# A change to a kernel

A Trainium2 kernel in raw Bass for eight cores. Each change is traced through the code before it is run; then its result is given, and at the end why.

## The inputs

From the reference program:

~~~python
D_MODEL = 2048
BATCH = 4
SEQ = 2048
DEPTH = 1
DEC_BATCH = 128
DEC_SEQ = 4
PAST_LEN = 16384
MIX_WIDTH = D_MODEL
C_CONV = MIX_WIDTH // 2
C_POOL = MIX_WIDTH - C_CONV
CONV_HEADS = 8
CONV_HEAD_DIM = C_CONV // CONV_HEADS
CONV_WIDTH = 31
POOL_WINDOWS = (2, 4, 8, 16)
N_POOL_GROUPS = len(POOL_WINDOWS)
POOL_GROUP = C_POOL // N_POOL_GROUPS
MAX_WINDOW = max(POOL_WINDOWS)
D_FF = 4 * D_MODEL
N_META = 16
EPS = 1e-6
def setup_inputs(seed: int = 0) -> dict:
    key = jax.random.key(seed)
    ks = jax.random.split(key, 20)
    f32 = jnp.float32
    n = lambda k, s, sc: jax.random.normal(k, s, f32) * sc
    return {
        "x_prompt": n(ks[0], (BATCH, SEQ, D_MODEL), 1.0),
        "x_sample": n(ks[1], (DEC_BATCH, DEC_SEQ, D_MODEL), 1.0),
        "state_conv": n(ks[2], (DEPTH, DEC_BATCH, CONV_WIDTH - 1, C_CONV), 0.5),
        "state_pool": n(ks[3], (DEPTH, DEC_BATCH, MAX_WINDOW - 1, C_POOL), 1.0),
        "meta_tokens": n(ks[4], (N_META, D_MODEL), 1.0),
        "norm_mix_g": 1.0 + n(ks[5], (DEPTH, D_MODEL), 0.02),
        "w_in": n(ks[6], (DEPTH, D_MODEL, 2 * C_CONV + C_POOL), D_MODEL ** -0.5),
        "w_dw": n(ks[7], (DEPTH, CONV_WIDTH, C_CONV), CONV_WIDTH ** -0.5),
        "b_dw": n(ks[8], (DEPTH, C_CONV), 0.02),
        "conv_ln_g": 1.0 + n(ks[9], (DEPTH, C_CONV), 0.02),
        "conv_ln_b": n(ks[10], (DEPTH, C_CONV), 0.02),
        "w_pool": n(ks[11], (DEPTH, N_POOL_GROUPS, POOL_GROUP, POOL_GROUP), POOL_GROUP ** -0.5),
        "pool_scale": 1.0 + n(ks[12], (DEPTH, C_POOL), 0.1),
        "w_out": n(ks[13], (DEPTH, C_CONV + C_POOL, D_MODEL), (C_CONV + C_POOL) ** -0.5),
        "norm_ffn_g": 1.0 + n(ks[14], (DEPTH, D_MODEL), 0.02),
        "w_up": n(ks[15], (DEPTH, D_MODEL, D_FF), D_MODEL ** -0.5),
        "w_down": n(ks[16], (DEPTH, D_FF, D_MODEL), D_FF ** -0.5),
        "final_norm_g": 1.0 + n(ks[17], (D_MODEL,), 0.02),
    }
~~~

## The kernel

This version passes the check below. Parts that the changes do not touch are left out, as marked.

~~~python
import contextlib
import numpy as np
import concourse.bass as bass
import concourse.mybir as mybir
from concourse.bass_utils import run_bass_kernel_spmd
F32 = mybir.dt.float32
BF16 = mybir.dt.bfloat16
AF = mybir.ActivationFunctionType
ALU = mybir.AluOpType
D = 2048
NPR = 1024
NH = 30
NS = 64
NSEQ = 16
PC = NH + NPR
NCOL = PC + NS
NTOK = NPR + NS
CC = 1024
DFF = 8192
EPS = 1e-6
WINDOWS = (2, 4, 8, 16)
UW = 1608
RW = 1600
XW = PC + NSEQ * 19
NR = 9
ARENA_BYTES = 212800
def bc(ap, dims):
    return bass.AP(ap.tensor, ap.offset, [list(ap.ap[0])] + [list(d) for d in dims])
TB = [(0, 512), (512, 512), (1024, 94)]
TBK = [(0, 512), (512, 512), (1024, 64)]
NG, GF = 4, 16
CA, CB0, CC0 = (512, 576), (0, 384), (384, 128)
NLATE = 7
FIRST = [("g", 0), ("a", 0), ("g", 1), ("a", 1), ("g", 2)]
MAIN = [("x", 7), ("x", 6), ("cv", 0), ("g", 3), ("ln", 0), ("a", 3), ("cv", 1), ("x", 5), ("ln", 1), ("pm", 3), ("g", 4),
        ("cv", 2), ("a", 4), ("ln", 2), ("x", 4), ("cv", 3), ("g", 5), ("ln", 3), ("pm", 2), ("a", 5), ("cv", 4), ("g", 6),
        ("ln", 4), ("a", 6), ("cv", 5), ("x", 3), ("ln", 5), ("g", 7), ("cv", 6), ("a", 7), ("ln", 6), ("x", 2), ("x", 1),
        ("x", 0), ("cv", 7), ("pm", 1), ("pm", 0), ("ln", 7)]
CHUNKS = FIRST + [("a", 2)] + [it for it in MAIN if it[0] in "gax"]
MIXED = [("a", 2, 0), ("g", 0, 2), ("a", 2, 1), ("a", 0, 2), ("g", 1, 2), ("a", 1, 2), ("g", 2, 2), ("a", 2, 2)]
ROW = {"a": 0, "g": CC, "x": 2 * CC}
GATE_ORDER = [(j, tb) for tb in range(3) for j in range(3)] + [(j, tb) for j in range(3, 8) for tb in range(3)]
def build():
    nc = bass.Bass("TRN2", target_bir_lowering=False)
    dr = lambda n, s, k="ExternalInput": nc.dram_tensor(n, s, F32, kind=k).ap()
    xs0_d = dr("xs0", [8, 128, 1024])
    xs1_d = dr("xs1", [8, 128, 1024])
    xs2_d = dr("xs2", [128, 16 * 94])
    xr_d = dr("xr", [4, 128, 4 * NTOK])
# ... lines 50 to 67 left out
    with contextlib.ExitStack() as st:
        arena = st.enter_context(nc.sbuf_tensor("arena", [128, ARENA_BYTES // 4], F32))
        psum = st.enter_context(nc.psum_tensor("psum", [128, 8, 512], F32))
        sem = lambda n: st.enter_context(nc.semaphore(n))
        def view(off, dtype, nelem):
            nb = nelem * (4 if dtype == F32 else 2)
            assert off % 4 == 0 and nb % 4 == 0 and off + nb <= ARENA_BYTES, (off, nb)
            v = arena[:, off // 4:(off + nb) // 4]
            return v if dtype == F32 else v.bitcast(dtype)
        cur = [0]
        def alloc(nbytes):
            o = cur[0]
            cur[0] += (nbytes + 31) // 32 * 32
            return o
# ... lines 82 to 101 left out
        GV = view(o_gv, F32, 48).rearrange("p (k c) -> p k c", k=3)
        PRM = view(o_prm, F32, 32).rearrange("p (j k) -> p j k", j=8)
        TAP = view(o_tap, F32, 256).rearrange("p (j k) -> p j k", j=8)
        I32 = view(o_i32, F32, 32)
        EPSC = view(o_eps, F32, 1)
        WP = view(o_wp, BF16, 2048).rearrange("p (g k d) -> p g k d", g=4, k=2)
        RSB = view(o_rs, F32, NCOL)
        UFP = view(o_ufp, F32, 752).rearrange("p (j t) -> p j t", j=8)
        XFP = view(o_xfp, F32, 752).rearrange("p (j t) -> p j t", j=8)
        RING = [view(o_ring + s * 4096, BF16, D) for s in range(NR)]
        W16 = [r.rearrange("p (c e) -> p c e", c=16) for r in RING]
        WL = [view(o_ht + i * 4096, BF16, D) for i in range(NLATE)]
        WL16 = [r.rearrange("p (c e) -> p c e", c=16) for r in WL]
        HT = view(o_ht, BF16, 16 * NCOL).rearrange("p (c t) -> p c t", c=16)
        H2T = view(o_ht, BF16, 16 * NTOK).rearrange("p (c t) -> p c t", c=16)
        HC = view(o_hc, BF16, 16 * NTOK).rearrange("p (c t) -> p c t", c=16)
        AT = view(o_hc, BF16, 16 * NTOK).rearrange("p (c t) -> p c t", c=16)
# ... lines 119 to 121 left out
        SQA = [view(o_z + 6016 + s * 2048, F32, 512) for s in range(4)]
        SQ2 = view(o_z + 6016 + 8192, F32, 16 * 94)
        ACCA = view(o_z + 6016 + 8192 + 6016, F32, NCOL)
        XB = [view(o_p + s * XW * 4, F32, XW) for s in range(2)]
        SAB = [view(o_p + (2 + s) * XW * 4, F32, XW) for s in range(2)]
        PD = [view(o_p + 4 * XW * 4 + s * XW * 2, BF16, XW) for s in range(4)]
        U = [view(o_u + s * UW * 2, BF16, UW) for s in range(3)]
        R = [view(o_z + q * RW * 2, BF16, RW) for q in range(4)]
        C32 = [view(o_c32 + s * NTOK * 4, F32, NTOK) for s in range(2)]
        V = view(o_v, F32, NTOK)
        CB = view(o_cb, BF16, NTOK)
        CSQ = view(o_cb + NTOK * 2, BF16, NTOK)
        WT = [view(o_wt + s * 2048, BF16, 1024).rearrange("p (q k m) -> p q k m", q=4, k=8) for s in range(2)]
        SIG = [view(o_sig + s * NCOL * 4, F32, NCOL) for s in range(2)]
        X1 = [view(o_p + d * NTOK * 4, F32, NTOK) for d in range(8)] + [view(o_z + d * NTOK * 4, F32, NTOK) for d in range(8)]
        X1Q = [view(o_p, F32, 4 * NTOK), view(o_p + 16 * NTOK, F32, 4 * NTOK), view(o_z, F32, 4 * NTOK), view(o_z + 16 * NTOK, F32, 4 * NTOK)]
        RR = [view(o_z + 8 * NTOK * 4 + s * 2048, F32, 512) for s in range(3)]
        SQL = [view(o_z + 8 * NTOK * 4 + s * 2304, F32, 576) for s in range(2)]
        ACC = view(o_z + 8 * NTOK * 4 + 3 * 2048, F32, NTOK)
        ACC4 = ACC[:, 512:1024]
        def bank(b, n=512):
            return psum[:, b, 0:n]
        units, RANK = {}, {}
        reader_of, count = [], {"act": 0, "dve": 0}
        def unit(name, engine):
            units[name] = len(reader_of)
            count[engine] += 1
            reader_of.append((engine, count[engine]))
            RANK[name] = count[engine]
        for kind, j in FIRST[:2]:
            unit((kind, j, 0), "dve")
        unit(("ss", 0, 0), "act")
        for kind, j in FIRST[2:]:
            unit((kind, j, 0), "dve")
        for kind, j in FIRST:
# ... lines 157 to 161 left out
        for kind, j in MAIN:
# ... lines 163 to 173 left out
        WO_ORDER = [(d, tb) for d in range(14) for tb in range(3)] + [(d, tb) for tb in range(3) for d in (14, 15)]
        for d, tb in WO_ORDER:
# ... lines 176 to 198 left out
        def done(name):
            return units[name] + 1
        LAST = [done((kind, j, 2)) for kind, j in CHUNKS]
# ... lines 202 to 206 left out
        BLK_WO, BLK_UP = 24, 40
        GI = {jt: n + 1 for n, jt in enumerate(GATE_ORDER)}
        RSI = {}
# ... lines 210 to 213 left out
        s_unit = sem("unit_done")
        s_read = {"act": sem("act_read_bank"), "dve": sem("dve_read_bank")}
        s_w = [sem("w_in%d" % i) for i in range(NR)]
        s_wl = [sem("w_late_in%d" % i) for i in range(NLATE)]
        s_x0 = [sem("x0_in%d" % i) for i in range(8)]
        s_x1 = [sem("x1_in%d" % i) for i in range(8)]
        s_x2 = sem("x2_in")
        s_gv, s_par, s_wp = sem("gv_in"), sem("par_in"), sem("wp_in")
        s_hist = [sem("hist_in%d" % i) for i in range(3)]
        s_xh = [sem("xhist_in%d" % i) for i in range(2)]
        s_xr = [sem("xr_in%d" % i) for i in range(4)]
        s_r = sem("r_in")
        s_const = sem("const_ready")
        s_sq, s_acc = sem("square"), sem("sum_step")
        s_hta, s_htd = sem("ht_act"), sem("ht_dve")
        s_ln0, s_rs = sem("ln_of_ss"), sem("rs_ready")
        s_sig, s_sgr = sem("sigmoid"), sem("sig_rs")
        s_u, s_xb, s_pstep, s_pool = sem("u_done"), sem("xb_done"), sem("pool_step"), sem("pool_done")
        s_wt, s_cb, s_m2 = sem("wt_ready"), sem("cb_ready"), sem("mu_sq")
        s_lv, s_rstd, s_z, s_sg, s_ct = sem("ln_v"), sem("rstd"), sem("z_ready"), sem("silu_gate"), sem("ct_ready")
# ... lines 234 to 236 left out
        def sync_program():
# ... lines 238 to 248 left out
            def load_xhist(k):
                if k == 0:
                    eng.wait_ge(s_acc, 34)
                    eng.wait_ge(s_hta, 16)
                if k >= 2:
                    eng.wait_ge(s_pool, k - 1)
                eng.dma_start(out=XB[k % 2][:, PC:XW], in_=xph_d[7 - k]).then_inc(s_xh[k % 2], 16)
            def load_r(j):
                eng.wait_ge(s_read["dve"], max(RANK[("a", j, tb)] for tb in range(3)))
                eng.wait_ge(s_u, j + 1)
                if j >= 1:
                    eng.wait_ge(s_unit, done(("cv", j - 1, 2)))
                for q in range(4):
                    for s in range(4):
                        eng.dma_start(out=R[q][32 * s:32 * s + 32, :],
                                      in_=U[j % 3][32 * q:32 * q + 32, 2 * s:2 * s + RW]).then_inc(s_r, 16)
            load_xhist(0)
            load_xhist(1)
            load_r(0)
            for kind, j in MAIN:
                if kind == "cv" and j < 7:
                    load_r(j + 1)
                if kind == "x" and 7 - j + 1 >= 2 and j > 0:
                    load_xhist(7 - j + 1)
            eng.wait_ge(s_pool, 8)
            eng.dma_start(out=X1Q[0], in_=xr_d[0]).then_inc(s_xr[0], 16)
            eng.wait_ge(s_unit, done(("pm", 0, 1, 2)))
            eng.wait_ge(s_r, 256 * 8)
            eng.dma_start(out=X1Q[1], in_=xr_d[1]).then_inc(s_xr[1], 16)
            eng.wait_ge(s_ct, 8)
            eng.dma_start(out=X1Q[2], in_=xr_d[2]).then_inc(s_xr[2], 16)
            eng.dma_start(out=X1Q[3], in_=xr_d[3]).then_inc(s_xr[3], 16)
            eng.wait_ge(s_unit, done(("wo", 15, 2)))
            eng.dma_start(out=uo_d, in_=UFP.rearrange("p j t -> p (j t)")).then_inc(s_out, 16)
            eng.dma_start(out=xo_d, in_=XFP.rearrange("p j t -> p (j t)")).then_inc(s_out, 16)
            eng.dma_start(out=nch_d, in_=sc_d[:, 4:30, :]).then_inc(s_copy, 16)
            eng.dma_start(out=nph_d, in_=sp_d[:, 4:15, :]).then_inc(s_copy, 16)
            n_out = 2
            for k, (c0, n) in enumerate((CA, CB0)):
                for d in range(0, 16, 2):
                    eng.wait_ge(s_y, 16 * k + d + 2)
# ... lines 290 to 300 left out
        def gpsimd_program():
            eng = nc.gpsimd
            def load_w(b):
                if b < BLK_WO:
                    kind, j = CHUNKS[b]
                    src = win_d[b]
                elif b < BLK_UP:
                    src = wout_d[b - BLK_WO]
                else:
                    g, i = divmod(b - BLK_UP, 32)
                    src = wup_d[16 * g + i] if i < 16 else wdn_d[16 * g + i - 16]
                if b >= NR:
                    eng.wait_ge(s_unit, LAST[b - NR])
                eng.dma_start(out=RING[b % NR], in_=src).then_inc(s_w[b % NR], 16)
            def load_hist(j):
                if j >= 3:
                    eng.wait_ge(s_r, 256 * (j - 2))
                eng.dma_start(out=U[j % 3][:, PC:PC + NSEQ * 34], in_=uch_d[j]).then_inc(s_hist[j % 3], 16)
            def sig_times_rs(j, tb):
                c0, n = TB[tb]
                eng.wait_ge(s_sig, GI[(j, tb)])
                eng.tensor_tensor(out=SIG[j % 2][:, c0:c0 + n], in0=SIG[j % 2][:, c0:c0 + n], in1=RSB[:, c0:c0 + n], op=ALU.mult
                                  ).then_inc(s_sgr, 1)
            load_w(0)
            eng.memset(onesf, 1.0).then_inc(s_const, 1)
            eng.memset(onesb, 1.0 / 128.0).then_inc(s_const, 1)
# ... lines 327 to 359 left out
            for b in range(NR + n, 168 - NLATE):
                load_w(b)
            eng.wait_ge(s_unit, done(("up", NG - 1, GF - 1, 2)))
            for i in range(NLATE):
                eng.dma_start(out=WL[i], in_=wdn_d[64 - NLATE + i]).then_inc(s_wl[i], 16)
        def tensor_program():
            eng = nc.tensor
            def begin(name):
                n = units[name]
                if n >= 8:
                    engine, rank = reader_of[n - 8]
                    eng.wait_ge(s_read[engine], rank)
                return n % 8
            def weights(b):
                eng.wait_ge(s_w[b % NR], 16 * (b // NR + 1))
                return b % NR
            def proj(name, slot, tb):
                c0, n = TB[tb]
                b = begin(name)
                for c in range(16):
                    ins = eng.matmul(bank(b, n), W16[slot][:, c, :], HT[:, c, c0:c0 + n], start=(c == 0), stop=(c == 15))
                ins.then_inc(s_unit, 1)
            def sum_squares(k, tb, src, steps):
                c0, n = (TBK if k else TB)[tb]
                b = begin(("ss", k, tb))
                eng.wait_ge(s_acc, steps)
                eng.matmul(bank(b, n), onesf, src[:, c0:c0 + n], start=True, stop=True).then_inc(s_unit, 1)
            eng.wait_ge(s_const, 6)
            slot = weights(0)
            b = begin((FIRST[0][0], FIRST[0][1], 0))
            for c in range(16):
# ... lines 391 to 394 left out
                ins = eng.matmul(bank(b), W16[slot][:, c, :], HT[:, c, 0:512], start=(c == 0), stop=(c == 15))
            ins.then_inc(s_unit, 1)
            for n in range(1, 5):
                kind, j = FIRST[n]
# ... lines 399 to 401 left out
            for c in range(16):
# ... lines 403 to 406 left out
                for n in range(5):
# ... lines 408 to 410 left out
                    if c == 15:
                        ins.then_inc(s_unit, 1)
            sum_squares(0, 1, ACCA, 34)
            sum_squares(0, 2, ACCA, 34)
            slot = weights(5)
            for name in MIXED:
                proj(name, CHUNKS.index(name[:2]), name[2])
            def conv(j):
                eng.wait_ge(s_wt, j + 1)
                eng.wait_ge(s_r, 256 * (j + 1))
                for tb, (c0, n) in enumerate(TBK):
                    b = begin(("cv", j, tb))
                    for k in range(8):
                        o = c0 + 8 * (k // 2) + k % 2
                        for q in range(4):
                            dst = psum[32 * q:32 * q + 32, b, 0:n]
                            if tb < 2:
                                rhs = R[q][:, o:o + n]
                            else:
                                dst = dst.rearrange("p (s t) -> p s t", s=NSEQ)
                                rhs = bc(R[q][:, PC - 1024 + o:], [[34, NSEQ], [1, 4]])
                            ins = eng.matmul(dst, WT[j % 2][:, q, k, :], rhs, start=(k == 0), stop=(k == 7))
                    ins.then_inc(s_unit, 1)
            def layer_norm(j):
                eng.wait_ge(s_cb, 6 * j + 6)
                for tb, (c0, n) in enumerate(TBK):
                    b = begin(("mu", j, tb))
                    eng.matmul(bank(b, n), onesb, CB[:, c0:c0 + n], start=True, stop=True).then_inc(s_unit, 1)
                    b = begin(("e2", j, tb))
                    eng.matmul(bank(b, n), onesb, CSQ[:, c0:c0 + n], start=True, stop=True).then_inc(s_unit, 1)
            def pool_mm(gi):
                eng.wait_ge(s_wp, 16)
                eng.wait_ge(s_pool, 8 - 2 * gi)
                for tb, (c0, n) in enumerate(TBK):
                    for oc in range(2):
                        b = begin(("pm", gi, oc, tb))
                        for kc in range(2):
                            src = PD[(7 - 2 * gi - kc) % 4]
                            if tb < 2:
                                out, rhs = bank(b, n), src[:, NH + c0:NH + c0 + n]
                            else:
                                out = bank(b, n).rearrange("p (s t) -> p s t", s=NSEQ)
                                rhs = bc(src[:, PC + 15:], [[19, NSEQ], [1, 4]])
                            ins = eng.matmul(out, WP[:, gi, kc, oc * 128:(oc + 1) * 128], rhs, start=(kc == 0), stop=(kc == 1))
                        ins.then_inc(s_unit, 1)
            n = 6
            for kind, j in MAIN:
                if kind in "gax":
                    slot = weights(n)
                    n += 1
                    for tb in range(3):
                        proj((kind, j, tb), slot, tb)
                if kind == "cv":
                    conv(j)
                if kind == "ln":
                    layer_norm(j)
                if kind == "pm":
                    pool_mm(j)
            def out_part(d, tb, slot, chunks, first, last):
                c0, n = TBK[tb]
                b = begin(("wo", d, tb)) if first else units[("wo", d, tb)] % 8
                for c in chunks:
                    ins = eng.matmul(bank(b, n), W16[slot][:, c, :], HC[:, c, c0:c0 + n], start=(first and c == chunks[0]),
                                     stop=(last and c == chunks[-1]))
                if last:
                    ins.then_inc(s_unit, 1)
            eng.wait_ge(s_ct, 7)
            eng.wait_ge(s_read["act"], RANK[("pm", 0, 1, 2)])
            most = [0, 1, 2, 3, 4, 5, 6] + list(range(8, 16))
            for d in range(2):
                slot = weights(BLK_WO + d)
                for tb in range(3):
                    out_part(d, tb, slot, most, True, False)
            eng.wait_ge(s_ct, 8)
            for d in range(2):
                for tb in range(3):
                    out_part(d, tb, (BLK_WO + d) % NR, [7], False, True)
            for d, tb in WO_ORDER[6:]:
                out_part(d, tb, weights(BLK_WO + d) if tb == 0 else (BLK_WO + d) % NR, list(range(16)), True, True)
            for g in range(NG):
                for f in range(GF):
                    slot = weights(BLK_UP + 32 * g + f)
                    for tb, (c0, n) in enumerate(TBK):
                        if g == 0 and f == 0:
                            sum_squares(1, tb, ACC, ACC_STEP[(1, 15, tb)])
                            eng.wait_ge(s_h2, WO_ORDER.index((15, tb)) + 1)
                        b = begin(("up", g, f, tb))
                        for c in range(16):
                            ins = eng.matmul(bank(b, n), W16[slot][:, c, :], H2T[:, c, c0:c0 + n], start=(c == 0), stop=(c == 15))
                        ins.then_inc(s_unit, 1)
                if g < NG - 1:
                    for d in range(16):
                        slot = weights(BLK_UP + 32 * g + 16 + d)
                        for tb, (c0, n) in enumerate(TBK):
# ... lines 505 to 507 left out
                            for f in range(16):
                                ins = eng.matmul(bank(b, n), W16[slot][:, f, :], AT[:, f, c0:c0 + n], start=(f == 0), stop=(f == 15))
                            ins.then_inc(s_unit, 1)
            def last_block(d):
                i = d - (16 - NLATE)
                if i < 0:
                    return W16[weights(BLK_UP + 32 * (NG - 1) + 16 + d)]
                eng.wait_ge(s_wl[i], 16)
                return WL16[i]
            def last_down(out, wd, c0, n):
                for f in range(16):
                    ins = eng.matmul(out, wd[:, f, :], AT[:, f, c0:c0 + n], start=(f == 0), stop=(f == 15))
                return ins
            def last_squares(k, c0, n, steps):
                b = begin(("ss", 2, k))
                eng.wait_ge(s_acc, steps)
                eng.matmul(bank(b, n), onesf, ACC[:, c0:c0 + n], start=True, stop=True).then_inc(s_unit, 1)
            for d in range(16):
                wd = last_block(d)
                for tb in (1, 2):
# ... lines 528 to 530 left out
                    b = begin(("da", d, tb))
                    last_down(bank(b, n), wd, c0, n).then_inc(s_unit, 1)
            for d in range(16):
                wd = last_block(d)
                c0, n = CB0
                b = begin(("db", d))
                last_down(bank(b, n), wd, c0, n).then_inc(s_unit, 1)
                if d == 1:
                    last_squares(1, 512, 512, ACC_A)
                    last_squares(2, 1024, 64, ACC_A)
            for q in range(4):
                c0, n = CC0
                b = begin(("dc", q))
                for i in range(4):
                    wd = last_block(4 * q + i)
                    ins = last_down(bank(b)[:, n * i:n * i + n], wd, c0, n)
                    if q == 0 and i == 2:
                        last_squares(0, CB0[0], CB0[1], ACC_B)
                ins.then_inc(s_unit, 1)
            b = begin(("ss", 2, 3))
            eng.wait_ge(s_acc, ACC_C)
            for i in range(4):
                ins = eng.matmul(bank(b, 128), onesf, ACC4[:, 128 * i:128 * i + 128], start=(i == 0), stop=(i == 3))
            ins.then_inc(s_unit, 1)
        ACC_STEP, SQ_STEP = {}, {}
        na, ns = 34, 33
        for d, tb in WO_ORDER:
# ... lines 558 to 562 left out
        SQ_LAST, ACC_LAST = {}, {}
# ... lines 564 to 570 left out
        ACC_A, ACC_B, ACC_C = ACC_LAST[("a", 15)], ACC_LAST[("b", 15)], ACC_LAST[("c", 3)]
        def scalar_program():
            eng = nc.scalar
            def got(name):
                eng.wait_ge(s_unit, done(name))
                return units[name] % 8
            def rsqrt_row(k, tb):
                c0, n = (TBK if k else TB)[tb]
                i = RSI[(k, tb)]
                b = got(("ss", k, tb))
                eng.activation(out=RSB[:, c0:c0 + n], in_=bank(b, n), func=AF.Ln, scale=1.0 / D, bias=EPSC).then_inc(s_read["act"], 1)
                eng.wait_ge(s_read["act"], RANK[("ss", k, tb)])
                eng.activation(out=RSB[:, c0:c0 + n], in_=RSB[:, c0:c0 + n], func=AF.Exp, scale=-0.5).then_inc(s_rs, 1)
            def prepare(tb, src, s_in, base):
                for c in range(16):
# ... lines 586 to 591 left out
                    else:
                        dst = SQA[c % 4]
                        if c >= 5:
                            eng.wait_ge(s_acc, (0 if tb == 0 else 19) + c - 4)
                        elif tb == 1:
                            eng.wait_ge(s_acc, 15)
                    eng.activation(out=dst, in_=src[:, c, :], func=AF.Square).then_inc(s_sq, 1)
            def sigmoid(j, tb):
                c0, n = TB[tb]
                eng.wait_ge(s_read["dve"], RANK[("g", j, tb)])
                eng.activation(out=SIG[j % 2][:, c0:c0 + n], in_=SIG[j % 2][:, c0:c0 + n], func=AF.Sigmoid).then_inc(s_sig, 1)
            tables = lambda name: eng.preload_act_table_set(name)
            LOGEXP, SIGM = "natural_log_exp_and_others", "sigmoid_and_others"
# ... lines 605 to 624 left out
            def conv_out(j):
                bias = PRM[:, j, 0:1]
                if j >= 2:
                    eng.wait_ge(s_ct, j - 1)
                if j >= 1:
                    eng.wait_ge(s_unit, done(("e2", j - 1, 2)))
                for tb, (c0, n) in enumerate(TBK):
                    b = got(("cv", j, tb))
                    eng.activation(out=CB[:, c0:c0 + n], in_=bank(b, n), func=AF.Identity, bias=bias).then_inc(s_cb, 1)
                    eng.activation(out=CSQ[:, c0:c0 + n], in_=bank(b, n), func=AF.Square, bias=bias).then_inc(s_cb, 1)
                    eng.activation(out=C32[j % 2][:, c0:c0 + n], in_=bank(b, n), func=AF.Identity, bias=bias
                                   ).then_inc(s_read["act"], 1)
            def norm_stats(j):
                if j >= 1:
                    eng.wait_ge(s_ct, j)
                for tb, (c0, n) in enumerate(TBK):
                    b = got(("mu", j, tb))
                    eng.activation(out=V[:, c0:c0 + n], in_=bank(b, n), func=AF.Square).then_inc(s_m2, 1)
                tables(LOGEXP)
                eng.wait_ge(s_read["dve"], RANK[("e2", j, 2)])
                eng.activation(out=V, in_=V, func=AF.Ln, bias=EPSC).then_inc(s_lv, 1)
                eng.wait_ge(s_lv, j + 1)
                eng.activation(out=V, in_=V, func=AF.Exp, scale=-0.5).then_inc(s_rstd, 1)
                tables(SIGM)
            def silu_gate(j):
                eng.wait_ge(s_z, j + 1)
                eng.activation(out=V, in_=C32[j % 2], func=AF.Sigmoid, bias=PRM[:, j, 2:3]).then_inc(s_sg, 1)
            due = None
            for kind, j in MAIN:
# ... lines 654 to 664 left out
                    norm_stats(j)
                    due = j
                if kind == "pm":
                    for tb, (c0, n) in enumerate(TBK):
                        for oc in range(2):
                            b = got(("pm", j, oc, tb))
                            jo = 2 * j + oc
                            eng.activation(out=HC[:, 8 + jo, c0:c0 + n], in_=bank(b, n), func=AF.Identity, scale=PRM[:, jo, 3:4]
                                           ).then_inc(s_read["act"], 1)
            silu_gate(7)
            tables(LOGEXP)
            def square(k, d, tb):
                c0, n = TBK[tb]
                i = SQ_STEP[(k, d, tb)]
                if d == 0:
                    dst = ACC[:, c0:c0 + n]
                else:
                    dst = RR[i % 3][:, 0:n]
                    if i > 36:
                        eng.wait_ge(s_acc, ACC_BEFORE[i - 3])
                eng.activation(out=dst, in_=X1[d][:, c0:c0 + n], func=AF.Square).then_inc(s_sq, 1)
            ACC_BEFORE = {i: ACC_STEP[key] for key, i in SQ_STEP.items()}
            for d, tb in WO_ORDER:
                c0, n = TBK[tb]
                eng.wait_ge(s_read["dve"], RANK[("wo", d, tb)])
                eng.activation(out=H2T[:, d, c0:c0 + n], in_=X1[d][:, c0:c0 + n], func=AF.Identity, scale=GV[:, 1, d:d + 1]
                               ).then_inc(s_h2, 1)
                square(1, d, tb)
            for g in range(NG):
                for f in range(GF):
                    for tb, (c0, n) in enumerate(TBK):
                        k = 48 * g + 3 * f + tb
                        if g == 0 and f == 0:
                            rsqrt_row(1, tb)
                        eng.wait_ge(s_read["dve"], RANK[("up", g, f, tb)])
                        eng.activation(out=AT[:, f, c0:c0 + n], in_=RR[k % 3][:, 0:n], func=AF.Square).then_inc(s_at, 1)
            def last_rsqrt(k, c0, n):
                b = got(("ss", 2, k))
                eng.activation(out=RSB[:, c0:c0 + n], in_=bank(b, n), func=AF.Ln, scale=1.0 / D, bias=EPSC).then_inc(s_read["act"], 1)
                eng.wait_ge(s_read["act"], RANK[("ss", 2, k)])
                eng.activation(out=RSB[:, c0:c0 + n], in_=RSB[:, c0:c0 + n], func=AF.Exp, scale=-0.5).then_inc(s_rs, 1)
            def last_square(k, i, src, dst):
                if i >= 3:
                    eng.wait_ge(s_acc, ACC_LAST[(k, i - 2)])
                eng.activation(out=dst, in_=src, func=AF.Square).then_inc(s_sq, 1)
            eng.wait_ge(s_at, 192)
            for d in range(16):
                c0, n = CA
                eng.wait_ge(s_read["dve"], RANK[("da", d, 2)])
                last_square("a", d, X1[d][:, c0:c0 + n], SQL[d % 2] if d else ACC[:, c0:c0 + n])
            eng.wait_ge(s_acc, ACC_A)
            for d in range(16):
                c0, n = CB0
                eng.wait_ge(s_read["dve"], RANK[("db", d)])
                last_square("b", d, X1[d][:, c0:c0 + n], SQL[d % 2][:, 0:n] if d else ACC[:, c0:c0 + n])
                if d == 1:
# ... lines 721 to 724 left out
            def times_g(q):
                for d in range(4 * q, 4 * q + 4):
                    eng.activation(out=X1[d][:, c0:c0 + n], in_=X1[d][:, c0:c0 + n], func=AF.Identity, scale=GV[:, 2, d:d + 1]
                                   ).then_inc(s_yg, 1)
            for q in range(4):
                eng.wait_ge(s_read["dve"], RANK[("dc", q)])
                src = X1Q[q].rearrange("p (d t) -> p d t", d=4)[:, :, c0:c0 + n]
                dst = SQL[q % 2][:, 0:512] if q else ACC4
# ... lines 733 to 741 left out
        def vector_program():
            eng = nc.vector
            def got(name):
                eng.wait_ge(s_unit, done(name))
                return units[name] % 8
            acc_n = [0]
            def add_square(dst, src, i):
                eng.wait_ge(s_sq, i)
                if acc_n[0]:
                    eng.wait_ge(s_acc, acc_n[0])
                eng.tensor_tensor(out=dst, in0=dst, in1=src, op=ALU.add).then_inc(s_acc, 1)
                acc_n[0] += 1
            def prepare(tb, src, s_in, base):
                for c in range(16):
                    if tb == 1 and c == 8:
                        gate(2, 0)
                    if c % 2 == 1:
                        eng.wait_ge(s_in[c // 2], 16)
                        eng.tensor_scalar(out=HT[:, c, 512 * tb:512 * tb + 512], in0=src[:, c, :], scalar1=GV[:, 0, c:c + 1],
                                          scalar2=None, op0=ALU.mult).then_inc(s_htd, 1)
                    if c >= 1:
                        add_square(ACCA[:, 512 * tb:512 * tb + 512], SQA[c % 4], base + c + 1)
            def prepare_last():
                eng.wait_ge(s_x2, 16)
                eng.tensor_tensor(out=HT[:, :, 1024:NCOL], in0=XS2, in1=bc(GV[:, 0, :], [[1, 16], [0, 94]]), op=ALU.mult
                                  ).then_inc(s_htd, 1)
                for h in (8, 4, 2, 1):
                    eng.wait_ge(s_sq, 17)
                    eng.wait_ge(s_acc, acc_n[0])
                    dst = SQ2[:, 0:94 * h] if h > 1 else ACCA[:, 1024:NCOL]
                    eng.tensor_tensor(out=dst, in0=SQ2[:, 0:94 * h], in1=SQ2[:, 94 * h:188 * h], op=ALU.add).then_inc(s_acc, 1)
                    acc_n[0] += 1
            def gate(j, tb):
                c0, n = TB[tb]
                b = got(("g", j, tb))
                eng.wait_ge(s_rs, RSI[(0, tb)])
                if j >= 2:
                    eng.wait_ge(s_read["dve"], RANK[("a", j - 2, tb)])
                eng.tensor_tensor(out=SIG[j % 2][:, c0:c0 + n], in0=bank(b, n), in1=RSB[:, c0:c0 + n], op=ALU.mult
                                  ).then_inc(s_read["dve"], 1)
            def glu(j, tb):
                c0, n = TB[tb]
                b = got(("a", j, tb))
                eng.wait_ge(s_sgr, GI[(j, tb)])
                if j >= 3:
                    eng.wait_ge(s_r, 256 * (j - 2))
                if tb < 2:
                    eng.tensor_tensor(out=U[j % 3][:, c0:c0 + n], in0=bank(b, n), in1=SIG[j % 2][:, c0:c0 + n], op=ALU.mult
                                      ).then_inc(s_read["dve"], 1)
                else:
                    eng.tensor_tensor(out=UFP[:, j, :], in0=bank(b, 94), in1=SIG[j % 2][:, 1024:NCOL], op=ALU.mult
                                      ).then_inc(s_read["dve"], 1)
                    eng.wait_ge(s_read["dve"], RANK[("a", j, 2)])
                    eng.tensor_copy(U[j % 3][:, 1024:PC], UFP[:, j, 0:30])
                    eng.wait_ge(s_hist[j % 3], 16 * (j // 3 + 1))
                    eng.tensor_copy(bc(U[j % 3][:, PC + 30:], [[34, NSEQ], [1, 4]]),
                                    UFP[:, j, 30:94].rearrange("p (s t) -> p s t", s=NSEQ)).then_inc(s_u, 1)
            def pool_in(j, tb):
# ... lines 800 to 807 left out
                else:
                    eng.tensor_tensor(out=XFP[:, j, :], in0=bank(b, 94), in1=RSB[:, 1024:NCOL], op=ALU.mult
                                      ).then_inc(s_read["dve"], 1)
                    eng.wait_ge(s_read["dve"], RANK[("x", j, 2)])
                    eng.tensor_copy(XB[k % 2][:, 1024:PC], XFP[:, j, 0:30])
                    eng.wait_ge(s_xh[k % 2], 16 * (k // 2 + 1))
# ... lines 814 to 816 left out
            def pooling(j):
# ... lines 818 to 833 left out
                if k >= 4:
                    eng.wait_ge(s_unit, done(("pm", (11 - k) // 2, 1, 2)))
                eng.scalar_tensor_tensor(out=PD[k % 4][:, NH:XW], in0=src[:, NH:XW], scalar=1.0 / w, in1=X[:, NH:XW],
                                         op0=ALU.mult, op1=ALU.subtract).then_inc(s_pool, 1)
            def taps(j):
                if j >= 2:
                    eng.wait_ge(s_unit, done(("cv", j - 2, 2)))
                eng.tensor_tensor(out=WT[j % 2].rearrange("p q k m -> p (q k) m"), in0=bc(I32, [[0, 32], [1, 32]]),
                                  in1=bc(TAP[:, j, :], [[1, 32], [0, 32]]), op=ALU.mult).then_inc(s_wt, 1)
            def centre(j):
                for tb, (c0, n) in enumerate(TBK):
                    be = got(("e2", j, tb))
                    bm = units[("mu", j, tb)] % 8
                    eng.wait_ge(s_m2, 3 * j + tb + 1)
                    eng.wait_ge(s_read["act"], RANK[("cv", j, tb)])
                    eng.tensor_tensor(out=C32[j % 2][:, c0:c0 + n], in0=C32[j % 2][:, c0:c0 + n], in1=bank(bm, n), op=ALU.subtract
                                      ).then_inc(s_read["dve"], 1)
                    eng.tensor_tensor(out=V[:, c0:c0 + n], in0=bank(be, n), in1=V[:, c0:c0 + n], op=ALU.subtract
                                      ).then_inc(s_read["dve"], 1)
            def normalise(j):
                eng.wait_ge(s_rstd, j + 1)
                eng.wait_ge(s_read["dve"], RANK[("e2", j, 2)])
                eng.scalar_tensor_tensor(out=C32[j % 2], in0=C32[j % 2], scalar=PRM[:, j, 1:2], in1=V, op0=ALU.mult, op1=ALU.mult
                                         ).then_inc(s_z, 1)
            def silu(j):
                eng.wait_ge(s_sg, j + 1)
                eng.scalar_tensor_tensor(out=HC[:, j, :], in0=C32[j % 2], scalar=PRM[:, j, 2:3], in1=V, op0=ALU.add, op1=ALU.mult
                                         ).then_inc(s_ct, 1)
            eng.wait_ge(s_gv, 16)
            prepare(0, XS0, s_x0, 0)
# ... lines 864 to 890 left out
                        silu(due)
                        due = None
                    if kind == "x":
                        pooling(j)
                if kind == "ln":
                    centre(j)
                    due = j
                    if j + 2 < 8:
                        taps(j + 2)
            normalise(7)
            silu(7)
            def mix_add(name, d, tb):
                c0, n = TBK[tb]
                b = got(name)
                eng.tensor_tensor(out=X1[d][:, c0:c0 + n], in0=bank(b, n), in1=X1[d][:, c0:c0 + n], op=ALU.add
                                  ).then_inc(s_read["dve"], 1)
            def take_square(k, d, tb):
                c0, n = TBK[tb]
                if d > 0:
                    i = SQ_STEP[(k, d, tb)]
                    add_square(ACC[:, c0:c0 + n], RR[i % 3][:, 0:n], i)
            for n, (d, tb) in enumerate(WO_ORDER):
                eng.wait_ge(s_xr[d // 4], 16)
                mix_add(("wo", d, tb), d, tb)
                if n >= 1:
                    take_square(1, *WO_ORDER[n - 1])
            take_square(1, *WO_ORDER[-1])
            for g in range(NG):
                for f in range(GF):
                    for tb, (c0, n) in enumerate(TBK):
                        k = 48 * g + 3 * f + tb
                        b = got(("up", g, f, tb))
# ... lines 923 to 929 left out
                if g < NG - 1:
                    for d in range(16):
                        for tb in range(3):
                            eng.wait_ge(s_read["dve"], RANK[("dn", g - 1, d, tb) if g else ("wo", d, tb)])
                            mix_add(("dn", g, d, tb), d, tb)
            def last_add(name, d, c0, n):
                b = got(name)
                eng.tensor_tensor(out=X1[d][:, c0:c0 + n], in0=bank(b, n), in1=X1[d][:, c0:c0 + n], op=ALU.add
                                  ).then_inc(s_read["dve"], 1)
            def scale_out(d, c0, n, rs, name):
                eng.wait_ge(s_rs, rs)
                eng.wait_ge(s_sq, SQ_LAST[name])
                eng.scalar_tensor_tensor(out=X1[d][:, c0:c0 + n], in0=X1[d][:, c0:c0 + n], scalar=GV[:, 2, d:d + 1],
                                         in1=RSB[:, c0:c0 + n], op0=ALU.mult, op1=ALU.mult).then_inc(s_y, 1)
            for d in range(16):
                for tb in (1, 2):
                    eng.wait_ge(s_read["dve"], RANK[("dn", NG - 2, d, tb)])
                    last_add(("da", d, tb), d, *TBK[tb])
                if d >= 2:
# ... lines 949 to 951 left out
            for d in range(16):
                eng.wait_ge(s_read["dve"], RANK[("dn", NG - 2, d, 0)])
                last_add(("db", d), d, *CB0)
                if d >= 2:
# ... lines 956 to 963 left out
            for q in range(4):
                b = got(("dc", q))
                x = X1Q[q].rearrange("p (d t) -> p d t", d=4)[:, :, c0:c0 + n]
                eng.wait_ge(s_read["dve"], RANK[("dn", NG - 2, 4 * q + 3, 0)])
                eng.tensor_tensor(out=x, in0=bank(b).rearrange("p (d t) -> p d t", d=4), in1=x, op=ALU.add).then_inc(s_read["dve"], 1)
                if q == 3:
# ... lines 970 to 976 left out
            for q in range(4):
                x = X1Q[q].rearrange("p (d t) -> p d t", d=4)[:, :, c0:c0 + n]
                eng.wait_ge(s_rs, RSI[(2, 3)])
                eng.wait_ge(s_yg, 4 * q + 4)
                eng.tensor_tensor(out=x, in0=x, in1=bc(RSB[:, c0:c0 + n], [[0, 4], [1, n]]), op=ALU.mult).then_inc(s_y, 1)
        sync_program()
        gpsimd_program()
# ... lines 984 to 987 left out
_NC_CACHE = {}
def kernel(x_prompt, x_sample, state_conv, state_pool, meta_tokens, norm_mix_g, w_in, w_dw, b_dw,
           conv_ln_g, conv_ln_b, w_pool, pool_scale, w_out, norm_ffn_g, w_up, w_down, final_norm_g):
    f = lambda a: np.ascontiguousarray(np.asarray(a, dtype=np.float32))
    x_prompt, x_sample, state_conv, state_pool, meta_tokens = map(f, (x_prompt, x_sample, state_conv, state_pool, meta_tokens))
    gv = np.stack([f(norm_mix_g)[0], f(norm_ffn_g)[0], f(final_norm_g)], axis=0)
    gv = f(gv.reshape(3, 16, 128).transpose(2, 0, 1).reshape(128, 48))
    prm = np.stack([f(b_dw)[0], f(conv_ln_g)[0], f(conv_ln_b)[0], f(pool_scale)[0]], axis=0)
    prm = f(prm.reshape(4, 8, 128).transpose(2, 1, 0).reshape(128, 32))
    tap = np.zeros((32, CC), np.float32)
    tap[0:31] = f(w_dw)[0]
    tap = f(tap.reshape(4, 4, 2, 8, 4, 32).transpose(1, 5, 3, 4, 0, 2).reshape(128, 256))
    i32 = f(np.tile(np.eye(32, dtype=np.float32), (4, 1)))
    cols = lambda w, cb: w.reshape(16, 128, w.shape[1] // cb, cb).transpose(2, 1, 0, 3).reshape(w.shape[1] // cb, 128, 16 * cb)
    win = cols(f(w_in)[0], 128)
    win = f(win[[ROW[kind] // 128 + j for kind, j in CHUNKS]])
    wout = f(cols(f(w_out)[0], 128))
    wup = f(cols(f(w_up)[0], 128))
    wdn = f(f(w_down)[0].reshape(4, 16, 128, 16, 128).transpose(0, 3, 2, 1, 4).reshape(64, 128, D))
    wpl = f(f(w_pool)[0].reshape(4, 2, 128, 256).transpose(2, 0, 1, 3).reshape(128, 2048))
    in_maps = []
    for i in range(8):
# ... lines 1010 to 1056 left out
~~~

## The check

Each version is built for the chip and then run in the instruction-level simulator with its race detector on. The run must end, and the outputs must be finite and agree with the reference within bounds. A version can fail by a data race, a semaphore race, a deadlock, NaN or inf, wrong values, a read of memory that it has not written, or a refusal by the build. The simulator fills memory that was never written with NaN and refuses most reads of bytes that still belong to an earlier tile.

## Change 1, to the kernel above

~~~diff
--- before.py
+++ after.py
@@ -32,10 +32,10 @@
 CA, CB0, CC0 = (512, 576), (0, 384), (384, 128)
 NLATE = 7
 FIRST = [("g", 0), ("a", 0), ("g", 1), ("a", 1), ("g", 2)]
-MAIN = [("x", 7), ("x", 6), ("cv", 0), ("g", 3), ("ln", 0), ("a", 3), ("cv", 1), ("x", 5), ("ln", 1), ("pm", 3), ("g", 4),
-        ("cv", 2), ("a", 4), ("ln", 2), ("x", 4), ("cv", 3), ("g", 5), ("ln", 3), ("pm", 2), ("a", 5), ("cv", 4), ("g", 6),
+MAIN = [("x", 7), ("x", 6), ("cv", 0), ("g", 3), ("ln", 0), ("a", 3), ("cv", 1), ("x", 5), ("ln", 1), ("g", 4),
+        ("cv", 2), ("a", 4), ("ln", 2), ("pm", 3), ("x", 4), ("cv", 3), ("g", 5), ("ln", 3), ("a", 5), ("cv", 4), ("pm", 2), ("g", 6),
         ("ln", 4), ("a", 6), ("cv", 5), ("x", 3), ("ln", 5), ("g", 7), ("cv", 6), ("a", 7), ("ln", 6), ("x", 2), ("x", 1),
-        ("x", 0), ("cv", 7), ("pm", 1), ("pm", 0), ("ln", 7)]
+        ("cv", 7), ("pm", 1), ("ln", 7), ("x", 0), ("pm", 0)]
 CHUNKS = FIRST + [("a", 2)] + [it for it in MAIN if it[0] in "gax"]
 MIXED = [("a", 2, 0), ("g", 0, 2), ("a", 2, 1), ("a", 0, 2), ("g", 1, 2), ("a", 1, 2), ("g", 2, 2), ("a", 2, 2)]
 ROW = {"a": 0, "g": CC, "x": 2 * CC}
@@ -221,7 +221,7 @@
         s_gv, s_par, s_wp = sem("gv_in"), sem("par_in"), sem("wp_in")
         s_hist = [sem("hist_in%d" % i) for i in range(3)]
         s_xh = [sem("xhist_in%d" % i) for i in range(2)]
-        s_xr = [sem("xr_in%d" % i) for i in range(4)]
+        s_xr = [sem("xr_in%d" % i) for i in range(7)]
         s_r = sem("r_in")
         s_const = sem("const_ready")
         s_sq, s_acc = sem("square"), sem("sum_step")
@@ -259,9 +259,7 @@
                 if j >= 1:
                     eng.wait_ge(s_unit, done(("cv", j - 1, 2)))
                 for q in range(4):
-                    for s in range(4):
-                        eng.dma_start(out=R[q][32 * s:32 * s + 32, :],
-                                      in_=U[j % 3][32 * q:32 * q + 32, 2 * s:2 * s + RW]).then_inc(s_r, 16)
+                    eng.dma_start(out=R[q], in_=bc(U[j % 3][32 * q:32 * q + 32, :], [[2, 4], [1, RW]])).then_inc(s_r, 16)
             load_xhist(0)
             load_xhist(1)
             load_r(0)
@@ -271,13 +269,14 @@
                 if kind == "x" and 7 - j + 1 >= 2 and j > 0:
                     load_xhist(7 - j + 1)
             eng.wait_ge(s_pool, 8)
-            eng.dma_start(out=X1Q[0], in_=xr_d[0]).then_inc(s_xr[0], 16)
+            for d in range(4):
+                eng.dma_start(out=X1[d], in_=xr_d[0, :, NTOK * d:NTOK * d + NTOK]).then_inc(s_xr[d], 16)
             eng.wait_ge(s_unit, done(("pm", 0, 1, 2)))
-            eng.wait_ge(s_r, 256 * 8)
-            eng.dma_start(out=X1Q[1], in_=xr_d[1]).then_inc(s_xr[1], 16)
+            eng.wait_ge(s_r, 64 * 8)
+            eng.dma_start(out=X1Q[1], in_=xr_d[1]).then_inc(s_xr[4], 16)
             eng.wait_ge(s_ct, 8)
-            eng.dma_start(out=X1Q[2], in_=xr_d[2]).then_inc(s_xr[2], 16)
-            eng.dma_start(out=X1Q[3], in_=xr_d[3]).then_inc(s_xr[3], 16)
+            eng.dma_start(out=X1Q[2], in_=xr_d[2]).then_inc(s_xr[5], 16)
+            eng.dma_start(out=X1Q[3], in_=xr_d[3]).then_inc(s_xr[6], 16)
             eng.wait_ge(s_unit, done(("wo", 15, 2)))
             eng.dma_start(out=uo_d, in_=UFP.rearrange("p j t -> p (j t)")).then_inc(s_out, 16)
             eng.dma_start(out=xo_d, in_=XFP.rearrange("p j t -> p (j t)")).then_inc(s_out, 16)
@@ -314,7 +313,7 @@
                 eng.dma_start(out=RING[b % NR], in_=src).then_inc(s_w[b % NR], 16)
             def load_hist(j):
                 if j >= 3:
-                    eng.wait_ge(s_r, 256 * (j - 2))
+                    eng.wait_ge(s_r, 64 * (j - 2))
                 eng.dma_start(out=U[j % 3][:, PC:PC + NSEQ * 34], in_=uch_d[j]).then_inc(s_hist[j % 3], 16)
             def sig_times_rs(j, tb):
                 c0, n = TB[tb]
@@ -417,7 +416,7 @@
                 proj(name, CHUNKS.index(name[:2]), name[2])
             def conv(j):
                 eng.wait_ge(s_wt, j + 1)
-                eng.wait_ge(s_r, 256 * (j + 1))
+                eng.wait_ge(s_r, 64 * (j + 1))
                 for tb, (c0, n) in enumerate(TBK):
                     b = begin(("cv", j, tb))
                     for k in range(8):
@@ -453,6 +452,15 @@
                                 rhs = bc(src[:, PC + 15:], [[19, NSEQ], [1, 4]])
                             ins = eng.matmul(out, WP[:, gi, kc, oc * 128:(oc + 1) * 128], rhs, start=(kc == 0), stop=(kc == 1))
                         ins.then_inc(s_unit, 1)
+            def out_part(d, tb, slot, chunks, first, last):
+                c0, n = TBK[tb]
+                b = begin(("wo", d, tb)) if first else units[("wo", d, tb)] % 8
+                for c in chunks:
+                    ins = eng.matmul(bank(b, n), W16[slot][:, c, :], HC[:, c, c0:c0 + n], start=(first and c == chunks[0]),
+                                     stop=(last and c == chunks[-1]))
+                if last:
+                    ins.then_inc(s_unit, 1)
+            most = [0, 1, 2, 3, 4, 5, 6] + list(range(10, 16))
             n = 6
             for kind, j in MAIN:
                 if kind in "gax":
@@ -464,27 +472,21 @@
                     conv(j)
                 if kind == "ln":
                     layer_norm(j)
-                if kind == "pm":
+                if kind == "pm" and j > 0:
                     pool_mm(j)
-            def out_part(d, tb, slot, chunks, first, last):
-                c0, n = TBK[tb]
-                b = begin(("wo", d, tb)) if first else units[("wo", d, tb)] % 8
-                for c in chunks:
-                    ins = eng.matmul(bank(b, n), W16[slot][:, c, :], HC[:, c, c0:c0 + n], start=(first and c == chunks[0]),
-                                     stop=(last and c == chunks[-1]))
-                if last:
-                    ins.then_inc(s_unit, 1)
             eng.wait_ge(s_ct, 7)
+            eng.wait_ge(s_read["act"], RANK[("pm", 1, 1, 2)])
+            for tb in range(2):
+                out_part(0, tb, weights(BLK_WO), most, True, False)
+            pool_mm(0)
+            out_part(0, 2, BLK_WO % NR, most, True, False)
+            for tb in range(3):
+                out_part(1, tb, weights(BLK_WO + 1), most, True, False)
+            eng.wait_ge(s_ct, 8)
             eng.wait_ge(s_read["act"], RANK[("pm", 0, 1, 2)])
-            most = [0, 1, 2, 3, 4, 5, 6] + list(range(8, 16))
-            for d in range(2):
-                slot = weights(BLK_WO + d)
-                for tb in range(3):
-                    out_part(d, tb, slot, most, True, False)
-            eng.wait_ge(s_ct, 8)
             for d in range(2):
                 for tb in range(3):
-                    out_part(d, tb, (BLK_WO + d) % NR, [7], False, True)
+                    out_part(d, tb, (BLK_WO + d) % NR, [7, 8, 9], False, True)
             for d, tb in WO_ORDER[6:]:
                 out_part(d, tb, weights(BLK_WO + d) if tb == 0 else (BLK_WO + d) % NR, list(range(16)), True, True)
             for g in range(NG):
@@ -784,7 +786,7 @@
                 b = got(("a", j, tb))
                 eng.wait_ge(s_sgr, GI[(j, tb)])
                 if j >= 3:
-                    eng.wait_ge(s_r, 256 * (j - 2))
+                    eng.wait_ge(s_r, 64 * (j - 2))
                 if tb < 2:
                     eng.tensor_tensor(out=U[j % 3][:, c0:c0 + n], in0=bank(b, n), in1=SIG[j % 2][:, c0:c0 + n], op=ALU.mult
                                       ).then_inc(s_read["dve"], 1)
@@ -910,7 +912,7 @@
                     i = SQ_STEP[(k, d, tb)]
                     add_square(ACC[:, c0:c0 + n], RR[i % 3][:, 0:n], i)
             for n, (d, tb) in enumerate(WO_ORDER):
-                eng.wait_ge(s_xr[d // 4], 16)
+                eng.wait_ge(s_xr[d if d < 4 else 3 + d // 4], 16)
                 mix_add(("wo", d, tb), d, tb)
                 if n >= 1:
                     take_square(1, *WO_ORDER[n - 1])
@@ -996,8 +998,8 @@
     prm = f(prm.reshape(4, 8, 128).transpose(2, 1, 0).reshape(128, 32))
     tap = np.zeros((32, CC), np.float32)
     tap[0:31] = f(w_dw)[0]
-    tap = f(tap.reshape(4, 4, 2, 8, 4, 32).transpose(1, 5, 3, 4, 0, 2).reshape(128, 256))
-    i32 = f(np.tile(np.eye(32, dtype=np.float32), (4, 1)))
+    tap = f(tap.reshape(4, 4, 2, 8, 4, 32).transpose(5, 1, 3, 4, 0, 2).reshape(128, 256))
+    i32 = f(np.repeat(np.eye(32, dtype=np.float32), 4, axis=0))
     cols = lambda w, cb: w.reshape(16, 128, w.shape[1] // cb, cb).transpose(2, 1, 0, 3).reshape(w.shape[1] // cb, 128, 16 * cb)
     win = cols(f(w_in)[0], 128)
     win = f(win[[ROW[kind] // 128 + j for kind, j in CHUNKS]])
~~~

### Trace

1. Hunks in order.
 - `MAIN` reordered: pm 3 after ln 2, pm 2 after cv 4, and the tail becomes x1, cv7, pm1, ln7, x0, pm0.
 - `s_xr` grows from 4 to 7 semaphores.
 - `load_r` uses 4 DMAs per j instead of 16, with a [32, 4, RW] source.
 - X1Q[0] is loaded as X1[0..3]. Waits on `s_r` go from 256 to 64 in sync, gpsimd, conv and glu.
 - `out_part` moves up, `most` drops chunks 8 and 9, and pool_mm(0) falls between the first wo parts.
 - The vector engine's xr index changes. `tap` and `i32` are permuted on the host.

2. R layout. Old partition was 32*s+m; the new row order of [32 m][4 s] gives 4*m+s. Is the weight table permuted to match? `transpose(5, 1, 3, 4, 0, 2)` puts (m, s) on partitions, and `np.repeat(eye, 4)` puts row m at partitions 4m..4m+3. At p=5, m=1 and s=1, so R holds U[32q+1, 2+col], and the tap is 8*(k//2)+2+k%2. conv's `o = c0 + 8 * (k // 2) + k % 2` completes that sum.

3. Source bounds: the last element is 6+1599=1605, below UW=1608. Later source dims step along the partition only, which the Trainium skill's DMA page requires; a source may repeat elements. Both sides hold 128*1600 elements. The Trainium skill does not say whether the builder wants equal ranks here.

4. `s_r` counts: 4 DMAs times 16 is 64 per j. conv(0) waits for 64, conv(7) for 512, and the X1Q[1] load for 64*8. Can load_r(j+1) fill conv(j)'s count? It first waits for `done(("cv", j - 1 + 1, 2))`, so conv(j) has already passed its own wait. No old constant remains in the printed lines.

5. xr loads. X1[0..3] cover 4*1088*4=17408 bytes at o_p, inside the 21728 bytes of XB and SAB, after `s_pool` 8. Semaphores 0..3 serve d=0..3; `3 + d // 4` gives 4, 5, 6 for d=4, 8, 12, the same numbers sync increments. That closes.

6. The gax order inside MAIN is unchanged, so CHUNKS and ring slots keep their numbers: x0 is block 23 and wo 0 is block 24. pooling at k=4 (x3) waits for pm 3 and at k=6 (x1) for pm 2; both precede on the tensor queue.

7. Banks at the tail. If units follow MAIN and then WO_ORDER, let pm0 be N..N+5, so x0 is N-3..N-1 and wo(0,0), wo(0,1) are N+6, N+7. They wait for the readers of N-2 and N-1, both x0. pm0 occupies the other six banks. wo(0,2)=N+8 waits for the reader of N and is issued after pool_mm(0). The first parts do not increment `s_unit`, so pm0's increments come first, as numbered. (The unit loop is partly left out.)

8. Chunks: pm1 writes HC 10 and 11 and pm0 writes 8 and 9. `most` skips 7, 8, 9, and the second part adds `[7, 8, 9]` after `s_ct` 8 and pm0's act reads. Every chunk is used once.

9. Now the vector loop around ln7. Printed lines are `silu(due)`, `due = None`, then `if kind == "x": pooling(j)` one level shallower, then `if kind == "ln": centre(j)`, `due = j`. So the pending LayerNorm is finished inside the branch that also serves x, before pooling. Does x itself trigger it? In the old order, items between ln6 and ln7 were x2, x1, x0, cv7, pm1, pm0, and `due = 7` would overwrite 6. The tail names only 7, so LayerNorm 6 must have been finished there, and the branch shown is the x branch. The exact condition is left out, but an x almost certainly drains `due`.

10. In the old order ln7 was last, so `due` was still 7 at the end and `normalise(7)`, `silu(7)` after the loop ran it once. In the new order x0 follows ln7, so the x0 trip runs normalise(7), silu(7) and then pooling(0). The unconditional `normalise(7)` and `silu(7)` after the loop remain and run a second time.

11. Does any line close the second run? normalise(7) waits for `s_rstd` 8 and the e2 read, both already met. It multiplies C32[1] again by the gain and V. silu(7) waits for `s_sg` 8, also already met, and rewrites HC[:, 7]. Nothing there waits for the tensor engine, which after `s_ct` 8 reads HC chunk 7 in `out_part(..., [7, 8, 9], ...)`. The write and the read are unordered.

12. The scalar side: its loop also keeps `due` and ends with an unconditional `silu_gate(7)`; its drain lines are left out. If it mirrors the vector loop and drains at x0, the tail's silu_gate(7) waits for `s_z` 8, already reached, and writes V while the second normalise(7) reads V and writes the C32 that silu_gate reads. That is a data race on both buffers.

13. If instead the scalar loop does not drain at x0, silu_gate(7) follows the pm0 copies. Those need pool_mm(0), which needs `s_pool` 8 from pooling(0), which stands behind silu(7) on the vector queue, which waits for `s_sg` 8. That would be a cycle. The printed lines do not settle which form holds; the mirrored drain is the likelier one, since each scalar step is paired with the vector step it feeds.

14. Weighing: layout, counts, banks and xr indices hold. The weak place is x0 after ln7 with the tail's explicit LayerNorm 7 untouched. The forecast is an unordered second pass over C32, V and HC chunk 7, with a deadlock as the alternative. A pass remains possible only if the unseen drain condition excludes this x.

Verdict before the run: it fails with a data race (chance of passing: 32 in 100).

### Result

The version failed with a data race.

~~~text
RaceCondition: Single-core race (core 0)
READ(arena) without proper synchronization with prior op WRITE(arena) which is DVE instruction #256, but this READ is only synchronized with DVE instructions through #254.
Prior Instruction I-12534 : DVE TensorScalarPtr out=[dt.float32@arena_set+45992:[[53200, 128], [1, 1088]]] in=[dt.float32@arena_set+45992:[[53200, 128], [1, 1088]], dt.float32@arena_set+269:[[53200, 128], [1, 1]], dt.float32@arena_set+47080:[[53200, 128], [1, 1088]]] op0=AluOpType.mult reverse0=False op1=AluOpType.mult reverse1=False apply_transpose=False is_tensor_scalar_addr=False is_scalar_tensor_tensor=True is_tensor_tensor_scan=False negate_second_output=False  update:S[z_ready]++1
Current Instruction I-12536 : DVE TensorScalarPtr out=[dt.bfloat16@arena_set+52368:[[106400, 128], [1, 1088]]] in=[dt.float32@arena_set+45992:[[53200, 128], [1, 1088]], dt.float32@arena_set+270:[[53200, 128], [1, 1]], dt.float32@arena_set+47080:[[53200, 128], [1, 1088]]] op0=AluOpType.add reverse0=False op1=AluOpType.mult reverse1=False apply_transpose=False is_tensor_scalar_addr=False is_scalar_tensor_tensor=True is_tensor_tensor_scan=False negate_second_output=False  update:S[ct_ready]++1
~~~

## Trying a fix

Steps 10 to 12 found it: #256 is the second `normalise(7)`, whose gain at 269 is `PRM[:, 7, 1:2]` and output C32[1] at 45992. The second `silu(7)` reads that; `s_sg` 8 was already met. Both tails, `silu_gate(7)` likewise, must lose their repeat.

~~~diff
--- before.py
+++ after.py
@@ -674,5 +674,4 @@
                             eng.activation(out=HC[:, 8 + jo, c0:c0 + n], in_=bank(b, n), func=AF.Identity, scale=PRM[:, jo, 3:4]
                                            ).then_inc(s_read["act"], 1)
-            silu_gate(7)
             tables(LOGEXP)
             def square(k, d, tb):
@@ -900,6 +899,4 @@
                     if j + 2 < 8:
                         taps(j + 2)
-            normalise(7)
-            silu(7)
             def mix_add(name, d, tb):
                 c0, n = TBK[tb]
~~~

With the repeats gone, `s_z`, `s_sg` and `s_ct` each end at 8, as their waiters expect. The vector queue passed its first `silu(7)`, so the scalar queue had already gated LayerNorm 7; otherwise step 13's cycle would have stopped it. The left-out scalar drain is therefore likely at x0. The remaining risk is a fault hidden behind this one, in the split `wo` groups or the new `X1` loads, whose counts and banks check out. Chance of passing: 87 in 100.

The patched version passed the check.

The run confirms both deletions together; neither was tested alone, and the patched version was not run on a chip. It cures the fault: LayerNorm 7 now runs once, inside the loop. The reordered `MAIN` and the rest of the change stay, and no wait is added. The try inferred the left-out scalar drain at x0. The pass shows that the scalar loop now makes the gate of LayerNorm 7, since `s_sg` still reaches 8; the drain lines themselves are not printed, so x0 remains the likely item. The printed lines show no other place to mend.

## Why change 1 failed

The deciding rule, from the message and the Trainium skill's VectorE page, is that program order on that engine does not make a read-after-write safe. Before the change ("ln", 7) ended `MAIN`, so the tail calls were the only run and their waits were fresh.

A chip (not run) would be harmed: a second gain and V multiplication corrupts `HC[:, 7]` for any read that comes after. The page's stale columns were measured on a read of the tail alone, so they do not show that this whole-row read would be stale.

The trace in hindsight. The forecast was right. Steps 10 and 11 decided it. Step 11 looked to `HC[:, 7]` against the tensor engine and step 12 to V and C32 against the scalar engine; the reported pair is nearer, within the vector engine.

Steps 9, 10 and 12 rested on left-out drain lines. The result settles step 13's doubt: the run got beyond the first `silu(7)`, so no cycle held it. The failed run already settles step 3's doubt about the build, since a version is built before it is run; the pass supports steps 2 to 8. The further races that steps 11 and 12 expected cannot arise in the patched version, where the tail calls are gone.

To carry over. When a schedule list is reordered so that another item follows the last LayerNorm, check whether the loop now drains the pending work that unconditional calls after the loop also perform. A repeated call meets its absolute semaphore waits with the old counts.
